# A change to a kernel

A Trainium2 kernel in Tile. Each change is traced through the code before it is run; then its result is given, and at the end why.

## The inputs

From the reference program:

~~~python
D_MODEL = 1024
BATCH = 1
SEQ = 512
DEPTH = 1
HEAD_DIM = 64
N_HEADS_DSA = 8
N_HEADS_MOBA = 8
N_IDX_HEADS = 4
IDX_DIM = 64
DSA_TOPK = 256
MOBA_BLOCK = 256
MOBA_TOPK = 3
N_BUCKETS = 32
MAX_DISTANCE = 128
D_FF = 2816
Q_BLOCK = 128
MOBA_Q_CHUNK = 32
EPS = 1e-6
W_DSA = N_HEADS_DSA * HEAD_DIM
W_MOBA = N_HEADS_MOBA * HEAD_DIM
W_IDX_Q = N_IDX_HEADS * IDX_DIM
SPLIT_SIZES = (W_DSA, W_DSA, W_DSA, W_MOBA, W_MOBA, W_MOBA, W_IDX_Q, IDX_DIM, N_IDX_HEADS, 2 * D_MODEL)
SPLIT_POINTS = tuple(int(v) for v in np.cumsum(SPLIT_SIZES)[:-1])
D_IN = int(sum(SPLIT_SIZES))
kernel_name = 'hybrid_dsa_moba_gated_macaron'
_drawn_inputs = setup_inputs
def setup_inputs(seed: int = 0) -> dict:
    key = jax.random.key(seed)
    ks = jax.random.split(key, 20)
    f32 = jnp.float32
    L = DEPTH
    def dense(k, shape):
        return jax.random.normal(k, shape, f32) * (shape[-2] ** -0.5)
    def gain(k, shape):
        return 1.0 + 0.02 * jax.random.normal(k, shape, f32)
    return {
        'x': jax.random.normal(ks[0], (BATCH, SEQ, D_MODEL), f32),
        'ffn1_norm': gain(ks[1], (L, D_MODEL)),
        'ffn1_w_gu': dense(ks[2], (L, D_MODEL, 2 * D_FF)),
        'ffn1_w_down': dense(ks[3], (L, D_FF, D_MODEL)),
        'mix_norm': gain(ks[4], (L, D_MODEL)),
        'w_in': dense(ks[5], (L, D_MODEL, D_IN)),
        'b_gate': 0.1 * jax.random.normal(ks[6], (L, 2 * D_MODEL), f32),
        'q_norm_dsa': gain(ks[7], (L, HEAD_DIM)),
        'k_norm_dsa': gain(ks[8], (L, HEAD_DIM)),
        'q_norm_moba': gain(ks[9], (L, HEAD_DIM)),
        'k_norm_moba': gain(ks[10], (L, HEAD_DIM)),
        'w_branch_dsa': dense(ks[11], (L, W_DSA, D_MODEL)),
        'w_branch_moba': dense(ks[12], (L, W_MOBA, D_MODEL)),
        'w_out': dense(ks[13], (L, D_MODEL, D_MODEL)),
        'ffn2_norm': gain(ks[14], (L, D_MODEL)),
        'ffn2_w_gu': dense(ks[15], (L, D_MODEL, 2 * D_FF)),
        'ffn2_w_down': dense(ks[16], (L, D_FF, D_MODEL)),
        'rel_bias': 0.1 * jax.random.normal(ks[17], (N_BUCKETS, N_HEADS_DSA + N_HEADS_MOBA), f32),
    }
def setup_inputs(seed=0):
    import zlib
    import numpy as np
    out = dict(_drawn_inputs(seed))
    spreads = {}
    factors = {'ffn1_norm': 4.873,
     'mix_norm': 5.413,
     'b_gate': 8.0,
     'q_norm_dsa': 8.0,
     'k_norm_dsa': 8.0,
     'q_norm_moba': 8.0,
     'k_norm_moba': 8.0,
     'ffn2_norm': 7.302,
     'rel_bias': 5.91}
    for name, (base, spread) in spreads.items():
        noise = np.random.default_rng([zlib.crc32(name.encode()), seed]).standard_normal(out[name].shape)
        drawn = base * np.exp(spread * noise) if base else spread * noise
        out[name] = __import__('jax').numpy.asarray(drawn.astype(out[name].dtype))
    for name, factor in factors.items():
        out[name] = (out[name] * factor).astype(out[name].dtype)
    return out
~~~

## The kernel

This version passes the check below.

~~~python
import math
from contextlib import ExitStack
import numpy as np
import concourse.bass as bass
import concourse.tile as tile
from concourse import mybir
from concourse._compat import with_exitstack
from concourse.masks import make_identity
F32 = mybir.dt.float32
F32R = mybir.dt.float32r
AF = mybir.ActivationFunctionType
ALU = mybir.AluOpType
P = 128
S = 512
D = 1024
F = 2816
DH = 64
NB = 32
TOPK = 128
EPS = 1e-6
BIG = 1e30
NQ = S // P
KD = D // P
NF = F // P
U_QA, U_KA, U_VA, U_QB, U_KB, U_VB, U_QI, U_KI, U_G = 0, 4, 8, 12, 16, 20, 24, 26, 27
C_G = 3396
NOSYNC = mybir.DependencyInfo(mybir.DependencyClass.NoSync, mybir.DependencyReason.DATA)
def f32(ap):
    return ap.bitcast(F32)
@with_exitstack
def block_kernel(ctx, tc, x, gains, wgu1, wd1, w_in, wb_a, wb_b, w_out, wgu2, wd2, rel_bias, onehot, out):
    nc = tc.nc
    def pool(name, bufs=1, **kw):
        return ctx.enter_context(tc.tile_pool(name=name, bufs=bufs, **kw))
    cp = pool("const")
    sb = pool("sb")
    ps = pool("ps", space=bass.MemoryType.PSUM)
    dr = pool("dr", space=bass.MemoryType.DRAM)
    uid = [0]
    group = {"kind": None, "ops": [], "load": None}
    def table_op(kind, *a, **k):
        def after(prior, make):
            op = make()
            for x in prior:
                tc.add_manual_dep(op.ins, x.ins.name, NOSYNC, reason="table set")
            return op
        if group["kind"] != kind:
            prior, group["kind"], group["ops"], group["load"] = group["ops"][-16:], kind, [], None
            group["load"] = after(prior, lambda: nc.scalar.preload_act_table_set(kind))
        op = after([group["load"]], lambda: nc.scalar.activation(*a, **k))
        group["ops"].append(op)
        return op
    def sigmoid(*a, **k):
        table_op("sigmoid_and_others", *a, AF.Sigmoid, **k)
    def log_exp(out, src, fn, **k):
        table_op("natural_log_exp_and_others", out, src, fn, **k)
    ctx.enter_context(tc.manual_schedule(engines={mybir.EngineType.PE}))
    def T(tag, bufs, shape=(P, S), dt=F32, p=sb):
        uid[0] += 1
        return p.tile(list(shape), dt, tag=tag, name=f"{tag}{uid[0]}", bufs=bufs)
    def tmp(dt=F32):
        return T("tmp", 8, (P, S), dt)
    def mmps():
        return T("mm", 3, p=ps)
    def sps():
        return T("s", 2, p=ps)
    def tps():
        return T("pt", 2, p=ps)
    def wtiles(n):
        return (T(t, 3, (P, 1024), dt)[:, 0:n] for t, dt in (("raw", F32), ("whi", F32R), ("wlo", F32R)))
    def wunit(src):
        raw, hi, lo = wtiles(src.shape[1])
        nc.sync.dma_start(raw, src)
        nc.scalar.activation(hi, raw, AF.Copy)
        nc.gpsimd.tensor_sub(lo, raw, f32(hi))
        return tuple(a.rearrange("p (k c) -> p k c", c=P) for a in (hi, lo))
    def mm3(pt, wh, wl, xh, xl, start, stop):
        nc.tensor.matmul(pt, wh, xh, start=start, stop=False)
        nc.tensor.matmul(pt, wh, xl, start=False, stop=False)
        nc.tensor.matmul(pt, wl, xh, start=False, stop=stop)
    def run(gen):
        for _ in gen:
            pass
    def together(gens):
        for _ in zip(*gens):
            pass
        for g in gens:
            run(g)
    def mmk(pt, w, xs):
        wh, wl = w
        n = wh.shape[1]
        for k in range(n):
            mm3(pt, wh[:, k, :], wl[:, k, :], xs[k][0], xs[k][1], k == 0, k == n - 1)
            yield
    def pair_a():
        return T("a", 16, (P, S), F32R), T("a", 16, (P, S), F32R)
    def split(dst, src):
        hi, lo = dst
        nc.scalar.activation(hi, src, AF.Copy)
        nc.vector.tensor_sub(lo, src, f32(hi))
        return dst
    HALF = (slice(0, DH), slice(DH, P))
    ident = cp.tile([P, P], F32, name="ident")
    make_identity(nc, ident)
    onesd = cp.tile([P, P], F32, name="onesd")
    nc.gpsimd.memset(onesd, 1.0 / D)
    bd = cp.tile([P, P], F32R, name="bd")
    nc.gpsimd.memset(f32(bd), 0.0)
    nc.gpsimd.memset(f32(bd)[0:DH, 0:DH], 1.0 / DH)
    nc.gpsimd.memset(f32(bd)[DH:P, DH:P], 1.0 / DH)
    idle = tmp()
    nc.vector.memset(idle, 0.0)
    warm = T("o", 1, p=ps)
    for _ in range(10):
        nc.tensor.matmul(warm[:, 0:S // 4], idle[:, 0:P], idle[:, 0:S // 4], start=True, stop=True)
    G_N1, G_MIX, G_N2, G_BG, G_QA, G_KA, G_QB, G_KB = 0, 8, 16, 24, 40, 41, 42, 43
    gT = cp.tile([P, 44], F32, name="gT")
    nc.scalar.dma_start(gT, gains)
    epst = cp.tile([P, 1], F32, name="epst")
    nc.gpsimd.memset(epst, EPS)
    gqk = cp.tile([P, 4], F32, name="gqk")
    for i, f in enumerate((0.0625, -0.5, 0.0625, -0.5)):
        nc.gpsimd.tensor_scalar(gqk[:, i:i + 1], gT[:, G_QA + i:G_QA + i + 1], f, None, op0=ALU.mult)
    def blocks(a):
        return a.rearrange("p (t c) -> p t c", c=P)
    def rev(a):
        o = a[:, P - 1:P]
        return bass.AP(o.tensor, o.offset, [list(o.ap[0]), [P, NQ], [-1, P]])
    def gcol(i):
        return gT[:, i:i + 1]
    h = [cp.tile([P, S], F32, name=f"h{c}") for c in range(KD)]
    def scaled(c, g0, src):
        xh = T("x", 16, (P, S), F32R)
        xl = T("x", 16, (P, S), F32R)
        g = gcol(g0 + c)
        nc.scalar.activation(xh, src, AF.Copy, scale=g)
        nc.vector.scalar_tensor_tensor(xl, src, g, f32(xh), op0=ALU.mult, op1=ALU.subtract)
        return xh, xl
    def squares(c, ssum):
        if c == 0:
            nc.scalar.activation(ssum, h[c], AF.Square)
        else:
            sq = tmp()
            nc.scalar.activation(sq, h[c], AF.Square)
            nc.vector.tensor_add(ssum, ssum, sq)
    def norm_tile(c, g0, ssum):
        x2 = scaled(c, g0, h[c])
        squares(c, ssum)
        return x2
    def rsqrt_parts(v):
        y, b = tmp(), tmp()
        log_exp(y, v, AF.Ln, bias=epst)
        log_exp(y, y, AF.Exp, scale=-0.5)
        nc.vector.scalar_tensor_tensor(b, v, EPS, y, op0=ALU.add, op1=ALU.mult)
        nc.vector.tensor_mul(b, b, y)
        return y, b
    def norm_r(ssum):
        p = tps()
        nc.tensor.matmul(p, onesd, ssum, start=True, stop=True)
        y, b = rsqrt_parts(p)
        r = T("R", 1)
        nc.vector.tensor_scalar(y, y, -0.5, None, op0=ALU.mult)
        nc.vector.scalar_tensor_tensor(r, b, -3.0, y, op0=ALU.add, op1=ALU.mult)
        return r
    PARTS = ((0, 8), (8, 8), (16, 6))
    def ffn(xs, wgu, wd, after, lead):
        tiles = []
        begun = [0]
        def start():
            f = begun[0]
            if f < NF:
                begun[0] += 1
                for pt, u in ((mmps(), f), (sps(), NF + f)):
                    tiles.append((pt, mmk(pt, wunit(wgu[u]), xs)))
        r = lead(tiles, start, begun)
        for f0, nf in PARTS:
            acts = []
            for f in range(f0, f0 + nf):
                if begun[0] <= f:
                    start()
                if f in hooks:
                    hooks.pop(f)()
                (pg, gg), (pu, gu) = tiles.pop(0), tiles.pop(0)
                run(gg)
                run(gu)
                g1, s, u1 = tmp(), tmp(), tmp()
                nc.vector.tensor_mul(g1, pg, r)
                sigmoid(s, g1)
                nc.vector.tensor_mul(u1, pu, r)
                nc.vector.tensor_mul(g1, g1, s)
                nc.vector.tensor_mul(u1, g1, u1)
                acts.append(split(pair_a(), u1))
            last = f0 + nf == NF
            for c in range(KD):
                pd = mmps()
                run(mmk(pd, wunit(wd[c][:, f0 * P:(f0 + nf) * P]), acts))
                nc.vector.scalar_tensor_tensor(h[c], pd, 0.5, h[c], op0=ALU.mult, op1=ALU.add)
                if last:
                    after(c)
    xs1 = []
    ss1 = T("os", 1)
    def lead1(tiles, start, begun):
        ws = []
        for k in range(KD):
            nc.sync.dma_start(h[k], x[k * P:(k + 1) * P, :])
            if k % 2 == 0:
                pieces = [a.rearrange("p (k u c) -> p k u c", k=2, c=P) for a in wtiles(1024)]
            raw, hi, lo = (a[:, k % 2] for a in pieces)
            for i in range(2):
                nc.sync.dma_start(raw[:, 2 * i:2 * i + 2],
                                  wgu1[i * NF:i * NF + 2, :, k * P:(k + 1) * P].rearrange("u p c -> p u c"))
            ws.append((raw, hi, lo))
        pts = [f() for f in (mmps, mmps, sps, sps)]
        for k, (raw, hi, lo) in enumerate(ws):
            xs1.append(scaled(k, G_N1, h[k]))
            nc.scalar.activation(hi, raw, AF.Copy)
            nc.vector.tensor_sub(lo, raw, f32(hi))
            squares(k, ss1)
            if k == KD - 1:
                r = norm_r(ss1)
            for u, pt in enumerate(pts):
                mm3(pt, hi[:, u], lo[:, u], *xs1[k], k == 0, k == KD - 1)
        for u in (0, 2, 1, 3):
            tiles.append((pts[u], ()))
        begun[0] = 2
        start()
        return r
    tab = cp.tile([NB + 1, 16], F32, name="tab")
    nc.gpsimd.memset(tab, BIG)
    fd = dr.tile([16, 640], F32, name="fd")
    ohs = []
    def load_tables():
        nc.sync.dma_start(tab[0:NB, :], rel_bias)
        for i in range(2):
            ohs.append(tmp()[0:NB + 1, 0:320])
            nc.sync.dma_start(ohs[i], onehot[:, i * 320:(i + 1) * 320])
        nc.scalar.activation(tab[0:NB, :], tab[0:NB, :], AF.Copy, scale=-1.0)
    def make_tables():
        for i in range(2):
            p = tps()
            nc.tensor.matmul(p[0:16, 0:320], tab, ohs[i], start=True, stop=True)
            frev = tmp()[0:16, 0:320]
            nc.vector.tensor_copy(frev, p[0:16, 0:320])
            nc.sync.dma_start(fd[:, i * 320:(i + 1) * 320], frev)
    hooks = {4: load_tables, 6: make_tables}
    def bias_tile(hd):
        t = T("bias", 2)
        f0 = fd[hd:hd + 1, 0:S]
        nc.sync.dma_start(t, bass.AP(f0.tensor, f0.offset, [[1, P], [1, S]]))
        return t
    us = []
    ss2 = T("os", 1)
    ffn(xs1, wgu1, wd1, lambda c: us.append(norm_tile(c, G_MIX, ss2)), lead1)
    steps = [0]
    late = []
    def later(n, fn):
        late.append((steps[0] + n, fn))
    def tick():
        steps[0] += 1
        for x in [x for x in late if x[0] <= steps[0]]:
            late.remove(x)
            x[1]()
    def flush():
        while late:
            late.pop(0)[1]()
    def unit(src, xs, post):
        p = mmps()
        for _ in mmk(p, wunit(src), xs):
            tick()
            yield
        post(p)
    def proj(u, post):
        return unit(w_in[u], us, post)
    def ki_post(p):
        kx = tmp()
        nc.vector.tensor_mul(kx, p, r2)
        for b in HALF:
            nc.scalar.activation(ki[0][b, :], kx[0:DH, :], AF.Copy)
        for b in HALF:
            nc.vector.tensor_sub(ki[1][b, :], kx[0:DH, :], f32(ki[0])[0:DH, :])
        wx = tmp()
        nc.scalar.activation(blocks(wx)[DH:DH + 4], rev(kx)[DH:DH + 4], AF.Copy, scale=0.5)
        def tok():
            p = tps()
            for t in range(NQ):
                nc.tensor.transpose(p[:, t * 4:(t + 1) * 4], wx[DH:DH + 4, t * P:(t + 1) * P],
                                    ident[DH:DH + 4, DH:DH + 4])
            nc.vector.tensor_copy(wtok.rearrange("p t c -> p (t c)"), p[:, 0:16])
        later(9, tok)
    def qi_post(p):
        qx = tmp()
        nc.vector.tensor_mul(blocks(qx), rev(p), rev(r2))
        for e, b in enumerate(HALF):
            q = T("a", 16, (P, S), F32R)
            nc.scalar.activation(q[b, :], qx[b, :], AF.Copy)
            nc.vector.tensor_sub(q[HALF[1 - e], :], qx[b, :], f32(q)[b, :])
            qi.append(q)
    def qk_post(p, gain, isq, dst):
        q1 = tmp()
        nc.vector.tensor_mul(q1, p, r2)
        sq = tmp()
        sh, sl = tmp(F32R), tmp(F32R)
        nc.scalar.activation(sh, q1, AF.Square)
        nc.gpsimd.tensor_mul(sq, q1, q1)
        nc.gpsimd.tensor_sub(sl, sq, f32(sh))
        def norm():
            p2 = mmps()
            nc.tensor.matmul(p2, bd, sh, start=True, stop=False)
            nc.tensor.matmul(p2, bd, sl, start=False, stop=True)
            y, b = rsqrt_parts(p2)
            nc.vector.scalar_tensor_tensor(b, b, -3.0, y, op0=ALU.add, op1=ALU.mult)
            t = T("q" if isq else "k", 2, (P, 2, S), F32R)
            if isq:
                nc.vector.tensor_mul(blocks(y), rev(q1), rev(b))
                low = t
            else:
                nc.vector.tensor_mul(y, q1, b)
                low = T("kl", 2, (P, S), F32R)
            for e, h1 in enumerate(HALF):
                h2 = HALF[1 - e]
                g = gain[h1]
                nc.scalar.activation(t[h1, e, :], y[h1, :], AF.Copy, scale=g)
                if not isq:
                    nc.scalar.activation(t[h2, e, :], y[h1, :], AF.Copy, scale=g)
                nc.vector.scalar_tensor_tensor(t[h2, e, :] if isq else low[h1, :], y[h1, :], g, f32(t)[h1, e, :],
                                               op0=ALU.mult, op1=ALU.subtract)
            dst.extend([t] if isq else [t, low])
        later(9, norm)
    def v_post(p, dst):
        vx = tmp()
        nc.vector.tensor_mul(vx, p, r2)
        def turn():
            pt = tps()
            for t in range(NQ):
                nc.tensor.transpose(pt[:, t * P:(t + 1) * P], vx[:, t * P:(t + 1) * P], ident)
            v = T("v", 2, (P, NQ, 2, 2, DH), F32R)
            src = pt.rearrange("p (t e d) -> p t e d", t=NQ, e=2)
            nc.scalar.activation(v[:, :, :, 0, :], src, AF.Copy)
            nc.vector.tensor_sub(v[:, :, :, 1, :], src, f32(v)[:, :, :, 0, :])
            dst.append(v.rearrange("p t e s d -> p t e (s d)"))
        later(6, turn)
    def qkv(br, pr):
        q, k, v = [], [], []
        u = (U_QA, U_QB)[br] + pr
        g = 2 * br
        return (q, k, v), [proj(u, lambda p: qk_post(p, gqk[:, g:g + 1], True, q)),
                           proj(u + 4, lambda p: qk_post(p, gqk[:, g + 1:g + 2], False, k)),
                           proj(u + 8, lambda p: v_post(p, v))]
    ki = [T("a", 16, (P, S), F32R) for _ in range(2)]
    qi = []
    wtok = cp.tile([P, NQ, 4], F32, name="wtok")
    WOFF = (0, 0, 256, 640)
    work = cp.tile([P, 1152], F32, name="work")
    def score(qt, hd):
        W = P * (qt + 1)
        acc = work[:, WOFF[qt]:WOFF[qt] + W]
        b = HALF[hd % 2]
        q = qi[hd][:, qt * P:(qt + 1) * P]
        p = sps()
        nc.tensor.matmul(p[:, 0:W], q, ki[0][:, 0:W], start=True, stop=False)
        nc.tensor.matmul(p[:, 0:W], q[b], ki[1][b, 0:W], start=False, stop=True)
        rl = tmp()
        nc.scalar.activation(rl[:, 0:W], p[:, 0:W], AF.Relu, scale=0.125)
        wc = wtok[:, qt, hd:hd + 1]
        if hd == 0:
            nc.vector.tensor_scalar(acc, rl[:, 0:W], wc, None, op0=ALU.mult)
        else:
            nc.vector.scalar_tensor_tensor(acc, rl[:, 0:W], wc, acc, op0=ALU.mult, op1=ALU.add)
        if hd == 3:
            dg = acc[:, qt * P:W]
            nc.gpsimd.affine_select(out=dg, in_=dg, pattern=[[-1, P]], compare_op=ALU.is_ge, fill=-3e38,
                                    base=P - 1, channel_multiplier=-1)
    def topk(qt):
        W = P * (qt + 1)
        acc = work[:, WOFF[qt]:WOFF[qt] + W]
        for _ in range(TOPK // 8):
            m8 = T("m8", 4, (P, 8))
            nc.vector.max(out=m8, in_=acc)
            nc.vector.match_replace(out=acc, in_to_replace=m8, in_values=acc, imm_value=-2e38)
        nc.vector.tensor_scalar(acc, acc, -2e38, BIG, op0=ALU.not_equal, op1=ALU.mult)
    PTW = 1664
    pts = [[cp.tile([P, PTW], F32R, name=f"pt{i}{j}") for j in range(2)] for i in range(2)]
    for i in range(2):
        for j in range(2):
            nc.gpsimd.memset(f32(pts[i][j])[:, 1408:1536], 0.0)
    def attention(br, pairs, outs, extra):
        sel = br == 0
        bias, prob, tms, osum = {}, {}, {}, {}
        def table(hd):
            if hd < 8:
                bias[hd] = bias_tile(br * 8 + hd)
        def rows(qt):
            return T(f"l{qt}", 1, (P, P * (qt + 1)))
        def masks(i):
            if sel and i < 32 and i % 4:
                hd, qt = divmod(i, 4)
                W = P * (qt + 1)
                tms[i] = rows(qt)
                nc.gpsimd.tensor_add(tms[i], bias[hd][:, S - W:S], work[:, WOFF[qt]:WOFF[qt] + W])
        def logits(i):
            if i >= 32:
                return
            hd, qt = divmod(i, 4)
            if qt == 0:
                table(hd + 1)
            e = hd % 2
            b = HALF[e]
            (q,), (k, kl), _ = pairs[hd // 2]
            W = P * (qt + 1)
            N = max(W, 256)
            p = sps()
            qb = q[:, e, qt * P:(qt + 1) * P]
            nc.tensor.matmul(p[:, 0:N], qb, k[:, e, 0:N], start=True, stop=False)
            nc.tensor.matmul(p[:, 0:N], qb[b], kl[b, 0:N], start=False, stop=True)
            masks(i + 1)
            pe = tms.pop(i) if i in tms else rows(qt)
            st = T("st", 8, (P, 4))
            nc.vector.tensor_tensor_reduce(out=pe, in0=p[:, 0:W], in1=pe if sel and qt else bias[hd][:, S - W:S],
                                           scale=1.0, scalar=3e38, op0=ALU.add, op1=ALU.min, accum_out=st[:, 0:1])
            log_exp(pe, pe, AF.Exp, bias=st[:, 0:1], scale=-1.0, accum_out=st[:, 1:2])
            nc.vector.reciprocal(st[:, 2:3], st[:, 1:2])
            nc.vector.tensor_scalar(pe, pe, st[:, 2:3], None, op0=ALU.mult)
            prob[i] = pe
        def turn(i):
            hd, qt = divmod(i, 4)
            pe = prob.pop(i)
            pp = tps()
            for kt in range(qt + 1):
                nc.tensor.transpose(pp[:, kt * P:(kt + 1) * P], pe[:, kt * P:(kt + 1) * P], ident)
            def dst(a):
                o = a[:, qt * P + P - 1:qt * P + P]
                return bass.AP(o.tensor, o.offset, [list(o.ap[0]), [384, qt + 1], [-1, P]])
            src = pp[:, 0:(qt + 1) * P].rearrange("p (k c) -> p k c", c=P)
            pth, ptl = pts[hd % 2]
            nc.scalar.activation(dst(pth), src, AF.Copy)
            nc.vector.tensor_sub(dst(ptl), src, dst(f32(pth)))
        def values(hd):
            e = hd % 2
            v = pairs[hd // 2][2][0]
            pth, ptl = pts[hd % 2]
            po = T("o", 1, p=ps)
            for kt in range(NQ):
                q0 = min(kt, 2) * P
                c = 384 * kt + q0
                nc.tensor.matmul(po[:, q0:S], v[:, kt, e, :], pth[:, c:c + S - q0], start=kt == 0, stop=False)
                nc.tensor.matmul(po[:, q0:S], v[:, kt, e, :], ptl[:, c:c + S - q0], start=False, stop=kt == NQ - 1)
            if e == 0:
                osum[0] = T("os", 1)
            ot = tmp()
            nc.scalar.activation(ot[0:DH, :], po[DH:P, :], AF.Copy)
            nc.vector.tensor_add(osum[0][e * DH:(e + 1) * DH, :], po[0:DH, :], ot[0:DH, :])
            if e == 1:
                outs.append(split(pair_a(), osum[0]))
        table(0)
        logits(0)
        yield 2
        logits(1)
        yield 1
        for i in range(32):
            logits(i + 2)
            yield 1
            turn(i)
            yield 1
            if i % 4 == 1 and i > 4:
                values(i // 4 - 1)
            if extra:
                extra.pop(0)()
            yield 1
        yield 3
        values(7)
    def weave(att, filler, ahead):
        for _ in range(ahead):
            next(filler, None)
        for n in att:
            for _ in range(n):
                next(filler, None)
    def chain(units):
        for u in units:
            yield from u
    def gate(gi, keep):
        def post(p):
            g1 = T("kl", 2) if gi in (3, 4) else tmp()
            nc.vector.tensor_mul(g1, p, r2)
            keep[gi] = g1
        return proj(U_G + gi, post)
    def branch(wb, c, o, post):
        return unit(wb[c], o, post)
    def opened(gi):
        g1 = gates.pop(gi)
        sigmoid(g1, g1, bias=gcol(G_BG + gi))
        return g1
    moba, dsa, jobs_b, jobs_a = [], [], [], []
    for br, pairs, jobs in ((1, moba, jobs_b), (0, dsa, jobs_a)):
        for pr in range(4):
            t, units = qkv(br, pr)
            pairs.append(t)
            jobs.append(units)
    ps3 = [mmps() for _ in range(3)]
    gens = [mmk(p, wunit(w_in[U_QB + 4 * i]), us) for i, p in enumerate(ps3[:2])]
    together(gens)
    for k, _ in enumerate(mmk(ps3[2], wunit(w_in[U_VB]), us)):
        if k == 0:
            r2 = norm_r(ss2)
    qk_post(ps3[0], gqk[:, 2:3], True, moba[0][0])
    qk_post(ps3[1], gqk[:, 3:4], False, moba[0][1])
    v_post(ps3[2], moba[0][2])
    for u, post in ((U_KI, ki_post), (U_QI, qi_post), (U_QI + 1, qi_post)):
        run(proj(u, post))
    ob, oa = [], []
    extra = [lambda qt=qt, hd=hd: score(qt, hd) for qt in range(1, NQ) for hd in range(4)]
    gates = {}
    fill = chain(jobs_b[1] + jobs_b[2] + jobs_b[3] + jobs_a[0] + [gate(KD + c, gates) for c in range(2)])
    weave(attention(1, moba, ob, extra), fill, 18)
    run(fill)
    for qt in range(1, NQ):
        topk(qt)
    mixb = [T("a", 16) for _ in range(KD)]
    for c in range(KD):
        if c + 2 < KD:
            run(gate(KD + c + 2, gates))
        g1 = opened(KD + c)
        run(branch(wb_b, c, ob, lambda p: nc.vector.tensor_mul(mixb[c], p, g1)))
    fill = chain(jobs_a[1] + jobs_a[2] + jobs_a[3] + [gate(c, gates) for c in range(5)])
    weave(attention(0, dsa, oa, []), fill, 18)
    run(fill)
    flush()
    mixed = []
    for c in range(KD):
        if c + 5 < KD:
            run(gate(c + 5, gates))
        g1 = opened(c)
        ma = tmp()
        run(branch(wb_a, c, oa, lambda p: nc.vector.tensor_mul(ma, p, g1)))
        nc.vector.tensor_add(ma, ma, mixb[c])
        if c < 4:
            m = T("qk"[c % 2], 2, (P, 2, S), F32R)
            dst = m[:, 0, :], m[:, 1, :]
        else:
            dst = pair_a()
        mixed.append(split(dst, ma))
    ss3 = T("os", 1)
    xs2 = []
    def wout_post(c, p):
        nc.vector.tensor_add(h[c], p, h[c])
        xs2.append(norm_tile(c, G_N2, ss3))
    ps2 = [mmps() for _ in range(2)]
    together([mmk(p, wunit(w_out[c]), mixed) for c, p in enumerate(ps2)])
    for c, p in enumerate(ps2):
        wout_post(c, p)
    for c in range(2, KD):
        run(unit(w_out[c], mixed, lambda p: wout_post(c, p)))
    def lead2(tiles, start, begun):
        start()
        together([t[1] for t in tiles])
        start()
        next(tiles[2][1])
        return norm_r(ss3)
    def emit(c):
        nc.sync.dma_start(out[c * P:(c + 1) * P, :], h[c])
    ffn(xs2, wgu2, wd2, emit, lead2)
def _onehot():
    i = np.arange(640)
    d = 511 - i
    df = np.maximum(d, 1).astype(np.float32)
    large = 16 + (np.log(df / np.float32(16)) / np.float32(math.log(8)) * np.float32(16)).astype(np.int32)
    b = np.where(d < 16, d, np.minimum(large, NB - 1))
    b = np.where(d < 0, NB, b)
    return (np.arange(NB + 1)[:, None] == b[None, :]).astype(np.float32)
def _units(w, cols=None):
    cols = range(0, w.shape[1], P) if cols is None else cols
    return np.stack([w[:, c:c + P].reshape(-1, P, P).transpose(1, 0, 2).reshape(P, -1) for c in cols])
def kernel(**inputs):
    import concourse.bacc as bacc
    from concourse.bass_utils import run_bass_kernel_spmd
    nc = bacc.Bacc("TRN2", target_bir_lowering=False, num_devices=1)
    arrays, args = {}, []
    def add(name, a):
        a = np.ascontiguousarray(a)
        arrays[f"in_{name}_dram"] = a
        args.append(nc.dram_tensor(f"in_{name}_dram", a.shape, mybir.dt.from_np(a.dtype), kind="ExternalInput").ap())
    w = {n: np.asarray(a)[0] for n, a in inputs.items() if n != "rel_bias"}
    gains = [w[n].reshape(-1, P) for n in ("ffn1_norm", "mix_norm", "ffn2_norm", "b_gate")]
    gains += [np.tile(w[n], 2)[None] for n in ("q_norm_dsa", "k_norm_dsa", "q_norm_moba", "k_norm_moba")]
    add("x", w["x"].T)
    add("gains", np.concatenate(gains).T)
    add("ffn1_w_gu", _units(w["ffn1_w_gu"]))
    add("ffn1_w_down", _units(w["ffn1_w_down"]))
    add("w_in", _units(w["w_in"], [P * u if u < U_G else C_G + P * (u - U_G) for u in range(U_G + 16)]))
    for name in ("w_branch_dsa", "w_branch_moba", "w_out", "ffn2_w_gu", "ffn2_w_down"):
        add(name, _units(w[name]))
    add("rel_bias", inputs["rel_bias"])
    add("onehot", _onehot())
    o = nc.dram_tensor("out_0_dram", (D, S), F32, kind="ExternalOutput").ap()
    with tile.TileContext(nc) as tc:
        block_kernel(tc, *args, o)
    r = run_bass_kernel_spmd(nc, [arrays], core_ids=[0])
    return np.ascontiguousarray(r.results[0]["out_0_dram"].T)[None]
~~~

## The check

Each version is built for the chip and then run in the instruction-level simulator with its race detector on. The run must end, and the outputs must be finite and agree with the reference within bounds. A version can fail by a data race, a semaphore race, a deadlock, NaN or inf, wrong values, a read of memory that it has not written, or a refusal by the build. The simulator fills memory that was never written with NaN and refuses most reads of bytes that still belong to an earlier tile. Tile gives a tile its slot at its first write; tiles of one tag take their slots in the order in which the code first writes them, while other ready work may be reordered; a deadlock over slots is found when the kernel is built. The race detector takes semaphore waits and drains, with what follows from them, as order. Queue order serves between TensorE's matmuls and transposes, except in the row-tile case below; on another engine it does not order a compute instruction's write after an earlier compute instruction's read, whatever the distance. It also counts as data races, when nothing orders them, two engines on one PSUM bank and 32-partition quadrant, reads included; two matmuls from different row tiles of one tiling mode into one bank and quadrant; and two Pool instructions in which different Q7 cores both read or both write the same 16 partitions, the cores being counted from each operand's start partition. A wait on an engine's compute instruction covers its earlier compute instructions. Most reads of SBUF or PSUM bytes last written under another tensor's name are refused, padding included.

## Change 1, to the kernel above

~~~diff
--- before.py
+++ after.py
@@ -22,13 +22,17 @@
 NQ = S // P
 KD = D // P
 NF = F // P
-U_QA, U_KA, U_VA, U_QB, U_KB, U_VB, U_QI, U_KI, U_G = 0, 4, 8, 12, 16, 20, 24, 26, 27
-C_G = 3396
+TMPS, RAWS = 9, 2
+AHEAD_A, AHEAD_B, GATES, GATES_B = 12, 12, 6, 2
+PIN = (0, 20, 28, 31)
+LAG = 9
+C_QA, C_KA, C_VA, C_QB, C_KB, C_VB, C_QI, C_KI, C_G = 0, 512, 1024, 1536, 2048, 2560, 3072, 3328, 3396
+U_QA, U_KA, U_QB, U_KB, U_QI, U_KI, U_G = 0, 4, 8, 12, 16, 18, 19
 NOSYNC = mybir.DependencyInfo(mybir.DependencyClass.NoSync, mybir.DependencyReason.DATA)
 def f32(ap):
     return ap.bitcast(F32)
 @with_exitstack
-def block_kernel(ctx, tc, x, gains, wgu1, wd1, w_in, wb_a, wb_b, w_out, wgu2, wd2, rel_bias, onehot, out):
+def block_kernel(ctx, tc, x, gains, wgu1, wd1, w_in, w_v, wb_a, wb_b, w_out, wgu2, wd2, rel_bias, onehot, out):
     nc = tc.nc
     def pool(name, bufs=1, **kw):
         return ctx.enter_context(tc.tile_pool(name=name, bufs=bufs, **kw))
@@ -59,7 +63,7 @@
         uid[0] += 1
         return p.tile(list(shape), dt, tag=tag, name=f"{tag}{uid[0]}", bufs=bufs)
     def tmp(dt=F32):
-        return T("tmp", 8, (P, S), dt)
+        return T("tmp", TMPS, (P, S), dt)
     def mmps():
         return T("mm", 3, p=ps)
     def sps():
@@ -67,12 +71,14 @@
     def tps():
         return T("pt", 2, p=ps)
     def wtiles(n):
-        return (T(t, 3, (P, 1024), dt)[:, 0:n] for t, dt in (("raw", F32), ("whi", F32R), ("wlo", F32R)))
+        return (T(t, b, (P, 1024), dt)[:, 0:n] for t, b, dt in (("raw", RAWS, F32), ("whi", 3, F32R), ("wlo", 3, F32R)))
+    def wsplit(raw, hi, lo, eng=nc.gpsimd):
+        nc.scalar.activation(hi, raw, AF.Copy)
+        eng.tensor_sub(lo, raw, f32(hi))
     def wunit(src):
         raw, hi, lo = wtiles(src.shape[1])
         nc.sync.dma_start(raw, src)
-        nc.scalar.activation(hi, raw, AF.Copy)
-        nc.gpsimd.tensor_sub(lo, raw, f32(hi))
+        wsplit(raw, hi, lo)
         return tuple(a.rearrange("p (k c) -> p k c", c=P) for a in (hi, lo))
     def mm3(pt, wh, wl, xh, xl, start, stop):
         nc.tensor.matmul(pt, wh, xh, start=start, stop=False)
@@ -213,8 +219,7 @@
         pts = [f() for f in (mmps, mmps, sps, sps)]
         for k, (raw, hi, lo) in enumerate(ws):
             xs1.append(scaled(k, G_N1, h[k]))
-            nc.scalar.activation(hi, raw, AF.Copy)
-            nc.vector.tensor_sub(lo, raw, f32(hi))
+            wsplit(raw, hi, lo, nc.vector)
             squares(k, ss1)
             if k == KD - 1:
                 r = norm_r(ss1)
@@ -325,27 +330,40 @@
                 nc.vector.scalar_tensor_tensor(t[h2, e, :] if isq else low[h1, :], y[h1, :], g, f32(t)[h1, e, :],
                                                op0=ALU.mult, op1=ALU.subtract)
             dst.extend([t] if isq else [t, low])
-        later(9, norm)
-    def v_post(p, dst):
-        vx = tmp()
-        nc.vector.tensor_mul(vx, p, r2)
-        def turn():
-            pt = tps()
-            for t in range(NQ):
-                nc.tensor.transpose(pt[:, t * P:(t + 1) * P], vx[:, t * P:(t + 1) * P], ident)
-            v = T("v", 2, (P, NQ, 2, 2, DH), F32R)
-            src = pt.rearrange("p (t e d) -> p t e d", t=NQ, e=2)
-            nc.scalar.activation(v[:, :, :, 0, :], src, AF.Copy)
-            nc.vector.tensor_sub(v[:, :, :, 1, :], src, f32(v)[:, :, :, 0, :])
-            dst.append(v.rearrange("p t e s d -> p t e (s d)"))
-        later(6, turn)
-    def qkv(br, pr):
-        q, k, v = [], [], []
+        later(LAG, norm)
+    def v_units(br, j, dsts, bank=mmps):
+        vs = []
+        def post(t, p):
+            for e, v in enumerate(vs):
+                src = p[:, e * P:(e + 1) * P].rearrange("p (e d) -> p e d", e=2)
+                nc.scalar.activation(v[:, t, :, 0, :], src, AF.Copy, scale=r2T[:, t:t + 1])
+                nc.vector.scalar_tensor_tensor(v[:, t, :, 1, :], src, r2T[:, t:t + 1], f32(v)[:, t, :, 0, :],
+                                               op0=ALU.mult, op1=ALU.subtract)
+        ws = [wunit(w_v[4 * br + 2 * j + i]) for i in range(2)]
+        wh, wl = ([a.rearrange("p k c -> p (k c)").rearrange("p (k c) -> p k c", k=4)[:, k] for a in w for k in range(4)]
+                  for w in zip(*ws))
+        for t in range(NQ):
+            if t % 2 == 0:
+                p = bank()
+            o = p[:, (t % 2) * 256:(t % 2 + 1) * 256]
+            b = slice(t * P, (t + 1) * P)
+            for k in range(KD):
+                mm3(o, us[k][0][:, b], us[k][1][:, b], wh[k], wl[k], k == 0, k == KD - 1)
+                if k % 2:
+                    tick()
+                    yield
+            if t == 1:
+                vs.extend(T("v", 3, (P, NQ, 2, 2, DH), F32R) for _ in dsts)
+                for v, dst in zip(vs, dsts):
+                    dst.append(v.rearrange("p t e s d -> p t e (s d)"))
+            if t % 2:
+                post(t - 1, p[:, 0:256])
+                post(t, o)
+    def qk_units(br, pr, q, k):
         u = (U_QA, U_QB)[br] + pr
         g = 2 * br
-        return (q, k, v), [proj(u, lambda p: qk_post(p, gqk[:, g:g + 1], True, q)),
-                           proj(u + 4, lambda p: qk_post(p, gqk[:, g + 1:g + 2], False, k)),
-                           proj(u + 8, lambda p: v_post(p, v))]
+        return [proj(u, lambda p: qk_post(p, gqk[:, g:g + 1], True, q)),
+                proj(u + 4, lambda p: qk_post(p, gqk[:, g + 1:g + 2], False, k))]
     ki = [T("a", 16, (P, S), F32R) for _ in range(2)]
     qi = []
     wtok = cp.tile([P, NQ, 4], F32, name="wtok")
@@ -373,9 +391,11 @@
     def topk(qt):
         W = P * (qt + 1)
         acc = work[:, WOFF[qt]:WOFF[qt] + W]
-        for _ in range(TOPK // 8):
+        for i in range(TOPK // 8):
             m8 = T("m8", 4, (P, 8))
-            nc.vector.max(out=m8, in_=acc)
+            op = nc.vector.max(out=m8, in_=acc)
+            if i == 0:
+                tc.add_manual_dep(op.ins, sums[PIN[qt]].ins.name, NOSYNC, reason="after the attention's own steps")
             nc.vector.match_replace(out=acc, in_to_replace=m8, in_values=acc, imm_value=-2e38)
         nc.vector.tensor_scalar(acc, acc, -2e38, BIG, op0=ALU.not_equal, op1=ALU.mult)
     PTW = 1664
@@ -383,6 +403,7 @@
     for i in range(2):
         for j in range(2):
             nc.gpsimd.memset(f32(pts[i][j])[:, 1408:1536], 0.0)
+    sums = {}
     def attention(br, pairs, outs, extra):
         sel = br == 0
         bias, prob, tms, osum = {}, {}, {}, {}
@@ -415,7 +436,7 @@
             masks(i + 1)
             pe = tms.pop(i) if i in tms else rows(qt)
             st = T("st", 8, (P, 4))
-            nc.vector.tensor_tensor_reduce(out=pe, in0=p[:, 0:W], in1=pe if sel and qt else bias[hd][:, S - W:S],
+            sums[i] = nc.vector.tensor_tensor_reduce(out=pe, in0=p[:, 0:W], in1=pe if sel and qt else bias[hd][:, S - W:S],
                                            scale=1.0, scalar=3e38, op0=ALU.add, op1=ALU.min, accum_out=st[:, 0:1])
             log_exp(pe, pe, AF.Exp, bias=st[:, 0:1], scale=-1.0, accum_out=st[:, 1:2])
             nc.vector.reciprocal(st[:, 2:3], st[:, 1:2])
@@ -477,9 +498,15 @@
     def chain(units):
         for u in units:
             yield from u
+    open_q = {}
     def gate(gi, keep):
         def post(p):
-            g1 = T("kl", 2) if gi in (3, 4) else tmp()
+            if gi in (3, 4):
+                g1 = T("kl", 2)
+            elif gi in (5, 6) and gi < GATES:
+                g1 = open_q.setdefault(0, T("q", 2, (P, 2, S)) if gi == 5 else None)[:, gi - 5, :]
+            else:
+                g1 = tmp()
             nc.vector.tensor_mul(g1, p, r2)
             keep[gi] = g1
         return proj(U_G + gi, post)
@@ -489,51 +516,57 @@
         g1 = gates.pop(gi)
         sigmoid(g1, g1, bias=gcol(G_BG + gi))
         return g1
-    moba, dsa, jobs_b, jobs_a = [], [], [], []
-    for br, pairs, jobs in ((1, moba, jobs_b), (0, dsa, jobs_a)):
-        for pr in range(4):
-            t, units = qkv(br, pr)
-            pairs.append(t)
-            jobs.append(units)
-    ps3 = [mmps() for _ in range(3)]
-    gens = [mmk(p, wunit(w_in[U_QB + 4 * i]), us) for i, p in enumerate(ps3[:2])]
-    together(gens)
-    for k, _ in enumerate(mmk(ps3[2], wunit(w_in[U_VB]), us)):
-        if k == 0:
-            r2 = norm_r(ss2)
+    moba, dsa = ([([], [], []) for _ in range(4)] for _ in range(2))
+    def qk(br, pr):
+        return qk_units(br, pr, *(dsa, moba)[br][pr][0:2])
+    def vv(br, j, **kw):
+        return v_units(br, j, [a[2] for a in (dsa, moba)[br][2 * j:2 * j + 2]], **kw)
+    ps3 = [mmps() for _ in range(2)]
+    together([mmk(p, wunit(w_in[U_QB + 4 * i]), us) for i, p in enumerate(ps3)])
+    v0 = vv(1, 0, bank=sps)
+    next(v0)
+    r2 = norm_r(ss2)
+    for _ in range(6):
+        next(v0)
+    p = tps()
+    for t in range(NQ):
+        nc.tensor.transpose(p[:, t:t + 1], r2[0:1, t * P:(t + 1) * P], ident[0:1, 0:1])
+    r2T = cp.tile([P, NQ], F32, name="r2T")
+    nc.vector.tensor_copy(r2T, p[:, 0:NQ])
     qk_post(ps3[0], gqk[:, 2:3], True, moba[0][0])
     qk_post(ps3[1], gqk[:, 3:4], False, moba[0][1])
-    v_post(ps3[2], moba[0][2])
+    run(v0)
     for u, post in ((U_KI, ki_post), (U_QI, qi_post), (U_QI + 1, qi_post)):
         run(proj(u, post))
     ob, oa = [], []
     extra = [lambda qt=qt, hd=hd: score(qt, hd) for qt in range(1, NQ) for hd in range(4)]
     gates = {}
-    fill = chain(jobs_b[1] + jobs_b[2] + jobs_b[3] + jobs_a[0] + [gate(KD + c, gates) for c in range(2)])
-    weave(attention(1, moba, ob, extra), fill, 18)
+    fill = chain(qk(1, 1) + qk(1, 2) + [vv(1, 1)] + qk(1, 3) + [gate(KD + c, gates) for c in range(GATES_B)]
+                 + qk(0, 0) + [vv(0, 0)])
+    weave(attention(1, moba, ob, extra), fill, AHEAD_B)
     run(fill)
     for qt in range(1, NQ):
         topk(qt)
     mixb = [T("a", 16) for _ in range(KD)]
     for c in range(KD):
-        if c + 2 < KD:
-            run(gate(KD + c + 2, gates))
+        if c + GATES_B < KD:
+            run(gate(KD + c + GATES_B, gates))
         g1 = opened(KD + c)
         run(branch(wb_b, c, ob, lambda p: nc.vector.tensor_mul(mixb[c], p, g1)))
-    fill = chain(jobs_a[1] + jobs_a[2] + jobs_a[3] + [gate(c, gates) for c in range(5)])
-    weave(attention(0, dsa, oa, []), fill, 18)
+    fill = chain(qk(0, 1) + qk(0, 2) + [vv(0, 1)] + qk(0, 3) + [gate(c, gates) for c in range(GATES)])
+    weave(attention(0, dsa, oa, []), fill, AHEAD_A)
     run(fill)
     flush()
     mixed = []
     for c in range(KD):
-        if c + 5 < KD:
-            run(gate(c + 5, gates))
+        if c + GATES < KD:
+            run(gate(c + GATES, gates))
         g1 = opened(c)
         ma = tmp()
         run(branch(wb_a, c, oa, lambda p: nc.vector.tensor_mul(ma, p, g1)))
         nc.vector.tensor_add(ma, ma, mixb[c])
-        if c < 4:
-            m = T("qk"[c % 2], 2, (P, 2, S), F32R)
+        if c < 3:
+            m = T("kqk"[c], 2, (P, 2, S), F32R)
             dst = m[:, 0, :], m[:, 1, :]
         else:
             dst = pair_a()
@@ -566,9 +599,9 @@
     b = np.where(d < 16, d, np.minimum(large, NB - 1))
     b = np.where(d < 0, NB, b)
     return (np.arange(NB + 1)[:, None] == b[None, :]).astype(np.float32)
-def _units(w, cols=None):
-    cols = range(0, w.shape[1], P) if cols is None else cols
-    return np.stack([w[:, c:c + P].reshape(-1, P, P).transpose(1, 0, 2).reshape(P, -1) for c in cols])
+def _units(w, cols=None, n=P):
+    cols = range(0, w.shape[1], n) if cols is None else cols
+    return np.stack([w[:, c:c + n].reshape(-1, P, n).transpose(1, 0, 2).reshape(P, -1) for c in cols])
 def kernel(**inputs):
     import concourse.bacc as bacc
     from concourse.bass_utils import run_bass_kernel_spmd
@@ -585,7 +618,10 @@
     add("gains", np.concatenate(gains).T)
     add("ffn1_w_gu", _units(w["ffn1_w_gu"]))
     add("ffn1_w_down", _units(w["ffn1_w_down"]))
-    add("w_in", _units(w["w_in"], [P * u if u < U_G else C_G + P * (u - U_G) for u in range(U_G + 16)]))
+    add("w_in", _units(w["w_in"], [c + P * i for c, n in ((C_QA, 4), (C_KA, 4), (C_QB, 4), (C_KB, 4), (C_QI, 2),
+                                                          (C_KI, 1), (C_G, 16)) for i in range(n)]))
+    add("w_v", np.concatenate([_units(w["w_in"][r:r + S], [c], 256) for c0 in (C_VA, C_VB) for c in (c0, c0 + 256)
+                               for r in (0, S)]))
     for name in ("w_branch_dsa", "w_branch_moba", "w_out", "ffn2_w_gu", "ffn2_w_down"):
         add(name, _units(w[name]))
     add("rel_bias", inputs["rel_bias"])
~~~

### Trace

**Step 1. The diff, hunk by hunk.**
- Constants: `TMPS, RAWS = 9, 2`, lead and gate counts, `PIN`, `LAG`; unit indices lose the V units.
- Signature: new DRAM input `w_v`.
- `tmp()` gets 9 slots, `raw` 2; `wsplit` is factored out and `lead1` uses it.
- `v_post` and `qkv` go. `v_units` puts tokens on the partitions, in `mm` or `s` banks, with tag `v` at 3 slots. `qk_units` remains.
- `topk` pins its first `max` behind `sums[PIN[qt]]`; `attention` fills `sums`.
- `gate` may use tag `q` for gi 5 and 6.
- Prologue: two projections, `v0` from `s` banks, `r2T` by transposes.
- The fill chains are reordered and the lead is 12. `mixed` takes k, q, k and then pairs of `a`.
- Host: `_units` with `n`, and `w_in` and `w_v` packing.

**Step 2. Host layout.** The `w_in` units are QA 0-3, KA 4-7, QB 8-11, KB 12-15, QI 16-17, KI 18, G 19-34. These match the `U_` names, and `proj(u + 4)` still reaches K. `_units(w[r:r+S], [c], 256)` gives one [128, 1024] unit per 512 rows. The order is branch, column half, row half, so `w_v[4 * br + 2 * j + i]` picks the right one. The argument order agrees with the signature.

**Step 3. Space, in bytes per partition.**
- `sb` after the change: tmp 18432, raw 8192, whi and wlo 24576, a 32768, x 32768, R and os 4096, bias 4096, q and k 16384, kl 4096, v 12288, l0-l3 5120, m8 128, st 256 with padding to 32. Sum 163200.
- `const`: three squares 1536, gT/epst/gqk 256, h 16384, tab and wtok 128, work 4608, pts 26624, r2T 32. Sum 49568.
- Total 212768, against about 208 KiB. It fits with little left, on the printed tiles. Whether hidden constants take some of that is not printed.
- PSUM stays 3+2+2+1 = 8 banks.

**Step 4. V arithmetic.** `mm3(o, us_hi[:,b], us_lo[:,b], wh[k], wl[k])` gives us.T @ w, 128 tokens by 256 columns, with the same three products. `wh` has 8 entries of [128, 256] in row order. The scale per token is now per partition, `r2T[:, t:t+1]`. ScalarE and VectorE both accept a [P,1] operand, and VectorE has only `src` in PSUM. The view `(e d)` into `v[:, t, :, 0, :]` is [128, 2, 64], the old layout.

**Step 5. Two groups in one bank.** Does the `start` of t=1 spoil columns 0:256? The t=0 group has ended by then. The Trainium skill's PSUM page says the flag clears bits and not data, and nothing accumulates into that half again. The `post` calls come after both groups, so no read overlaps a matmul; Tile orders ScalarE and VectorE accesses to one bank.

**Step 6. `r2T`.** `r2` holds the same row on every partition, because `onesd` sums over all of them. The four transposes take [1,128] with `ident[0:1,0:1]` to `p[:, t:t+1]`, all fp32 and from one row tile, and the copy reads exactly 0:4. Does `v0` read `r2T` before it exists? One plus six `next` calls make seven yields; `post` for t=0,1 runs on the ninth. `r2T` is written before `run(v0)`.

**Step 7. Timing of q and k.** `values(h)` for h≤6 is emitted after 12+3+3(4h+5)+2 = 32+12h fill steps, and `logits(m)` after 9+3m for m≥2. Pair 1: the k post is at step 17 and its norm at 25; `logits(8)` is at 33. Pair 2: norms at 33 and 41, first use at 57, slot freed by `logits(7)` at 30. Pair 3: norms at 65 and 73, first use at 81, slot freed by `logits(15)` at 54. The unpacking `(q,), (k, kl)` always finds its entries. Pair 0 of the next branch has its norms at 97 and 105.

**Step 8. Tag `v` with 3 slots.** `vv(1,1)` covers steps 33-48. Its first posts come at 41: pair 2 takes the third slot, pair 3 needs pair 0's. Pair 0's last reader is `values(1)`, emitted after step 44. So the first write precedes the freeing reader in code; is that a cycle? TensorE is in fixed order. Between 41 and 44 it needs one `mm` bank for t=2 and one for the norm at 41; the blocked post holds the third. The next `mm` tile is at 49, after `values(1)`. The blocked copies hold no `tmp`, and other ScalarE and VectorE work may pass them. `values(1)` then frees the slot, and there is no cycle. The last post is at 49, and pair 2 is first read at 80. In the second branch the numbers repeat; `vv(0,0)` posts at 105, when pairs 1 and 2 are free (68 and 92).

**Step 9. Tag `tmp`, tightest place.** At step 97 two gates are held, q's `q1, sh, sl` are held, and k's post adds four: nine exactly. The norm's `y` waits for `sh, sl`, released by the two `p2` matmuls, which do not need `y`. It proceeds.

**Step 10. Weight slots.** `v_units` holds two of three `whi`/`wlo` slots; the next unit uses the third. In `lead1` the third `raw` piece waits for k=0,1 to be split, which needs only DMAs listed earlier. Closed.

**Step 11. Gates and `mixed`.** Gates 3 and 4 take `kl` at 97 and 105, freed by `logits(23)` at 78 and `logits(31)` at 102. Gate 5 takes a `q` slot; `mixed[1]` takes the other. For tag `a`, `oa` holds 8 and `mixb` 8. After c=3, 4 and 5 the free slots are 2, 1 and 0. At c=6 only `mixb[6]` is freed, so the low half waits. Branch 7 on TensorE does not read `mixed`; it frees all of `oa`, and its multiply needs only an `mm` bank and a `tmp`. The wait ends.

**Step 12. `topk` pins.** `sums` at 20, 28 and 31 are filled by the first attention before `topk` is traced. Both ends are VectorE and the edge points backwards. The score and mask dependences stay tracked through `work`.

**Step 13. Weighing.** No race, wrong index or unwritten read was found. The riskiest new access is pair 3's write into pair 0's `v` slot, closed by `values(1)` standing before the next `mmps()` at step 49. The residual doubts are the narrow margin (H) and the two slot waits (D). The forecast is a pass.

Verdict before the run: it passes the check (chance of passing: 80 in 100).

### Result

The version passed the check.

## Why change 1 passed

A near version deadlocked:

~~~text
DeadlockException: Deadlock detected!
Tile tmp786_4230 (needed by I-4233, InstTensorTensor from kernel.py::307) is waiting for a slot of tag 'tmp' of pool 'sb' (bufs=6); all of that tag's slots are held by tmp720_3955, tmp742_4054, tmp760_4133, tmp783_4226, tmp784_4228, tmp785_4229.
Tile bias955_5055 (needed by I-5056, InstDMACopy from kernel.py::251) is waiting for a slot of tag 'bias' of pool 'sb' (bufs=1); all of that tag's slots are held by bias954_5053.
Tile whi891_4685 (needed by I-4688, InstActivation from kernel.py::76) is waiting for a slot of tag 'whi' of pool 'sb' (bufs=3); all of that tag's slots are held by whi809_4354, whi882_4630, whi887_4665.
[cut]
~~~

From that version to this one (the hunks that bear on the fault; 11 others are left out):

~~~diff
--- before.py
+++ after.py
@@ -23,6 +23,8 @@
 KD = D // P
 NF = F // P
-TMPS = 6
-AHEAD_A, AHEAD_B, GATES = 12, 12, 6
+TMPS, RAWS = 9, 2
+AHEAD_A, AHEAD_B, GATES, GATES_B = 12, 12, 6, 2
+PIN = (0, 20, 28, 31)
+LAG = 9
 C_QA, C_KA, C_VA, C_QB, C_KB, C_VB, C_QI, C_KI, C_G = 0, 512, 1024, 1536, 2048, 2560, 3072, 3328, 3396
 U_QA, U_KA, U_QB, U_KB, U_QI, U_KI, U_G = 0, 4, 8, 12, 16, 18, 19
@@ -247,5 +250,5 @@
     hooks = {4: load_tables, 6: make_tables}
     def bias_tile(hd):
-        t = T("bias", 1)
+        t = T("bias", 2)
         f0 = fd[hd:hd + 1, 0:S]
         nc.sync.dma_start(t, bass.AP(f0.tensor, f0.offset, [[1, P], [1, S]]))
~~~

The easiest break was a slot cycle on `tmp`. The near version ran `TMPS = 6`; its message says one tile needed by an InstTensorTensor waits while six tiles hold every slot. Three held tiles are consecutive (`tmp783`, `tmp784`, `tmp785`) and the waiter is `tmp786`, which fits `q1`, `sq`, `sh` and `sl` of one `qk_post`, with `sl` written last. The other three, `tmp720`, `tmp742` and `tmp760`, are likely the two gates and the Q unit's `q1`, in the first attention's fill where `qk(0, 0)` follows the gates.

Under Tile's rule that tiles of one tag are first written in code order, `sl` precedes the Q norm's `y` and `b`. The Q `q1` frees only after that norm, and K's `sq` only after `sl`. So three held plus four needed is seven, against six.

This version has `TMPS, RAWS = 9, 2`. With Q's `sh` and `sl` still held the count is 2 + 3 + 4 = 9. The two matmuls into `p2` need no `tmp`, so they free two slots for `y` and `b`. The lines for `bias` and `whi` in the message are likely downstream waits; `bias` also went from one slot to two, and no run isolates that.

On a chip. No chip run of this version is shown, and a pass in the simulator leaves that open.

The trace in hindsight. The forecast was right. Step 9 decided it: two gates, Q's three and K's four make nine, and the norm proceeds because the `p2` matmuls release `sh` and `sl`. It did not say that `sl` must get its slot before the norm's `y`, which is what six slots break. The recounts agree: 212768 bytes of about 208 KiB, `values(1)` after step 44, the `v` posts at 41 and 49. The pass settles the narrow margin left open in step 3, and the slot waits of steps 8 and 11 in the build. Step 3 counted the printed tiles only, and it said itself that hidden constants are not printed.

To carry over. When a change reorders fill units or alters a tag's slot count, count at the worst step the tiles held across units plus all tiles the next post must write before anything it waits on can free one, in first-write order.
